# Hybrid layer: stick-breaking attention plus state-space branch, then output projection

A Trainium2 kernel in Tile, and a series of changes to it. Each change is traced through the code, then its result is given.

The kernel normalises and modulates x into h, kept as high and low halves h_hi and h_lo, and multiplies them by w_in pieces that are split the same way into whi and wlo. The state-space groups run first. Then the rounds over head pairs trace scores, scans, transposes and values, while a generator of side jobs (projections, gates, the turn to w_out, output tiles) is stepped between them by fill, side_step and more. ahead() loads weight pieces into two raw slots, splits them (once pinned, on the vector and gpsimd engines), and keeps at["wide"] and at["done"] so that only a bounded number of splits is outstanding. Once pinned[0] is set, K keeps every engine's instructions in the order in which the code traces them, and after() and tick() choose where delayed work falls in that order. Data dependencies and slot releases are tracked, so each instruction waits for the writers and readers before it that its own access conflicts with, except that between two PE instructions a data dependency gives queue order only.

## The inputs

The reference program's inputs, by name, type and shape:

~~~text
x: float32 [1, 1024, 1024]
c: float32 [1, 1024]
w_ada: float32 [1, 1024, 3072]
b_ada: float32 [1, 3072]
norm_in_gain: float32 [1, 1024]
w_in: float32 [1, 1024, 6672]
conv_w: float32 [1, 4, 1536]
conv_b: float32 [1, 1536]
dt_bias: float32 [1, 16]
a_log: float32 [1, 16]
d_skip: float32 [1, 16]
sb_norm_gain: float32 [1, 1024]
ssm_norm_gain: float32 [1, 1024]
w_out: float32 [1, 2048, 1024]
norm_f_gain: float32 [1024]
~~~

## The kernel

This version passes the check below. Parts that the changes do not touch are left out, as marked.

~~~python
from contextlib import ExitStack
import concourse.bass as bass
import concourse.tile as tile
from concourse import mybir
from concourse.masks import make_identity
from concourse._compat import with_exitstack
F32 = mybir.dt.float32
F32R = mybir.dt.float32r
AF = mybir.ActivationFunctionType
ALU = mybir.AluOpType
AX = mybir.AxisListType
P = 128
S = 1024
D = 1024
KT = 8
TB = 8
HALF = 512
DP = 6672
EPS = 1e-6
C_Q, C_K, C_V, C_Z, C_XBC, C_DT, C_ZS = 0, 1024, 2048, 3072, 4096, 5632, 5648
@with_exitstack
def hybrid_layer_kernel(
# ... lines 23 to 40 left out
):
    nc = tc.nc
    pinned = [False]
    def K(ins):
        return tc.keep_in_program_order(ins) if pinned[0] else ins
    class Engine:
        def __init__(self, eng):
            self.eng = eng
        def __getattr__(self, name):
            op = getattr(self.eng, name)
            return lambda *args, **kw: K(op(*args, **kw))
    V, A, G, SP = Engine(nc.vector), Engine(nc.scalar), Engine(nc.gpsimd), Engine(nc.sync)
    T = nc.tensor
    cp = ctx.enter_context(tc.tile_pool(name="cp", bufs=1))
    hp = ctx.enter_context(tc.tile_pool(name="hp", bufs=1))
    wp = ctx.enter_context(tc.tile_pool(name="wp", bufs=2))
    sp = ctx.enter_context(tc.tile_pool(name="sp", bufs=2))
    dr = ctx.enter_context(tc.tile_pool(name="dr", bufs=1, space=bass.MemoryType.DRAM))
    pj = ctx.enter_context(tc.tile_pool(name="pj", bufs=2, space=bass.MemoryType.PSUM))
    pz = ctx.enter_context(tc.tile_pool(name="pz", bufs=4, space=bass.MemoryType.PSUM))
    pt = ctx.enter_context(tc.tile_pool(name="pt", bufs=1, space=bass.MemoryType.PSUM))
    pv = ctx.enter_context(tc.tile_pool(name="pv", bufs=1, space=bass.MemoryType.PSUM))
    uid = [0]
    def mk(pool, tag, shape, dtype=F32, bufs=None):
        uid[0] += 1
        kw = {} if bufs is None else {"bufs": bufs}
        return pool.tile(shape, dtype, tag=tag, name=f"{tag}_{uid[0]}", **kw)
    def const(name, shape, dtype=F32):
        return cp.tile(shape, dtype, tag=name, name=name)
    def big(dtype=F32):
        return mk(sp, "big", [P, S], dtype, bufs=8)
    def duo(dtype=F32):
        return mk(sp, "be", [P, 2, S], dtype, bufs=4)
    def bank(pool, tag):
        return mk(pool, tag, [P, HALF])
    rows = mk(sp, "cbm", [P, 2, P], bufs=2)[:, 0, :]
    SP.dma_start(rows[0:8, :], c.rearrange("o (k p) -> (o k) p", p=P))
    SP.dma_start(rows[8:24, :], b_ada[:, 0:2048].rearrange("o (k p) -> (o k) p", p=P))
    SP.dma_start(rows[24:32, :], norm_in_gain.rearrange("o (k p) -> (o k) p", p=P))
    ident = const("ident", [P, P])
    make_identity(nc, ident)
# ... lines 82 to 94 left out
    def late_consts():
        tri = const("tri", [P, P])
        G.affine_select(out=tri, in_=ones, compare_op=ALU.is_ge, fill=0.0, base=0,
                        pattern=[[1, P]], channel_multiplier=-1)
        tmp4 = mk(sp, "st", [P, 4, P], bufs=2)
        trigt = tmp4[:, 0, :]
        G.affine_select(out=trigt, in_=ones, compare_op=ALU.is_gt, fill=0.0, base=0,
# ... lines 102 to 130 left out
    def run(gen):
        for _ in gen:
            pass
    def chain(*gens):
        for g_ in gens:
            yield from g_
    def weave(*parts, until_first=False):
        live = [[g_, tot, 0.0] for g_, tot in parts]
        head = live[0]
        while live if not until_first else head in live:
            it = min(live, key=lambda z: z[2] / z[1])
            try:
                it[2] += next(it[0])
            except StopIteration:
                live.remove(it)
    h_hi, h_lo = [None] * KT, [None] * KT
    def wtile(dtype, tag):
        return mk(wp, tag, [P, 544], dtype, bufs={"raw": 2, "whi": 4, "wlo": 4}[tag])
    def split(raw, n, room=None):
        hi, lo = room or (wtile(F32R, "whi")[:, :n], wtile(F32R, "wlo")[:, :n])
        if pinned[0]:
            V.tensor_copy(hi, raw[:, :n])
        else:
            A.copy(hi, raw[:, :n])
        G.tensor_tensor(lo, raw[:, :n], hi.bitcast(F32), op=ALU.subtract)
        return hi, lo
    def load_f(col, tag="raw"):
        return [load_piece(("f", col, g), tag) for g in range(2)]
    def split_f(halves):
        return [split(raw, HALF) for raw in halves]
    pieces, ready, raws = [], [], []
    at = {"split": 0, "wide": 0, "done": 0}
    row = {}
    def load_piece(piece, tag="raw"):
        kind, a, g = piece[0], piece[1], piece[2]
        raw = wtile(F32, tag)
        if kind == "f":
            src = w_in[0][g * HALF:(g + 1) * HALF, a:a + P].rearrange("(k p) f -> p k f", p=P)
            SP.dma_start(raw[:, :HALF].rearrange("p (k f) -> p k f", f=P), src)
        elif kind == "v":
            src = w_in[0][2 * g * P:2 * (g + 1) * P, C_V + a * 256:C_V + (a + 1) * 256]
            SP.dma_start(raw[:, :HALF].rearrange("p (k f) -> p k f", f=256),
                         src.rearrange("(k p) f -> p k f", p=P))
        elif kind == "g":
            SP.dma_start(raw[:, :HALF], w_ada[0][a * P:(a + 1) * P, 2048 + g * HALF:2048 + (g + 1) * HALF])
        elif kind == "b":
            SP.dma_start(raw[0:1, :HALF], b_ada[:, 2048 + g * HALF:2048 + (g + 1) * HALF])
        else:
            src = piece[3][4 * g:4 * g + 4, :, a * P:(a + 1) * P]
            SP.dma_start(raw[:, :HALF].rearrange("p (k t) -> p k t", t=P), src.rearrange("k p t -> p k t"))
        return raw[:, :HALF]
    def load_upto(n):
        while len(raws) < min(len(pieces), n):
            raws.append(load_piece(pieces[len(raws)]))
    def ahead():
        n = at["split"]
        if n == len(pieces):
            return False
        load_upto(n + 1)
        kind, a, g = pieces[n][0], pieces[n][1], pieces[n][2]
        raw = raws[n]
        if kind in "gb":
            sl = slice(g * HALF, (g + 1) * HALF)
            if kind == "b":
                gate = row["sum"][0:1, sl]
                V.tensor_tensor(gate, gate, raw[0:1, :], op=ALU.add)
            elif a == 0:
                if g == 0:
                    row["sum"] = mk(sp, "sq", [P, S], bufs=2)
                V.tensor_scalar_mul(row["sum"][:, sl], raw, cact[:, 0:1])
            else:
                V.scalar_tensor_tensor(row["sum"][:, sl], raw, cact[:, a:a + 1], row["sum"][:, sl],
                                       op0=ALU.mult, op1=ALU.add)
        else:
            if at["wide"] - at["done"] == 5:
                return False
            room = [mk(sp, "st", [P, HALF], F32R, bufs=2) for _ in range(2)] if at["wide"] % 5 == 4 else None
            ready.append(split(raw, HALF, room))
            at["wide"] += 1
        at["split"] += 1
        after(3.0, lambda: load_upto(n + 3))
        return True
    def take(n):
        while len(ready) < n:
            assert ahead()
        got = ready[:n]
        del ready[:n]
        return got
    def used(n=1):
        at["done"] += n
    def mm_f(ps, wts, k, b):
        ws = slice(k % 4 * P, (k % 4 + 1) * P)
        whi, wlo = wts[k // 4]
        for n, (w, h) in enumerate(((whi, h_hi[k]), (whi, h_lo[k]), (wlo, h_hi[k]))):
            K(T.matmul(ps, w[:, ws], h[:, b * HALF:(b + 1) * HALF],
                       start=(k == 0 and n == 0), stop=(k == KT - 1 and n == 2)))
    def inproj_f(col, evac):
        wts = take(2) if pinned[0] else split_f(load_f(col))
        for b in range(2):
            ps = bank(pj, "pj")
            for k in range(KT):
                mm_f(ps, wts, k, b)
                if pinned[0]:
                    ahead()
                    if b and k % 4 == 3:
                        used()
                yield 0.7
            evac(b, ps)
    def inproj_v(vc, with_dt, v_tiles, dt_raw):
        n = 272 if with_dt else 256
        wts = {}
        if not with_dt:
            for q, (whi, wlo) in enumerate(take(4)):
                for k in range(2):
                    wts[2 * q + k] = (whi, wlo, slice(k * n, (k + 1) * n))
        else:
            for k0 in range(0, KT, 2):
                raw = wtile(F32, "raw")
                rv = raw[:, :2 * n].rearrange("p (k f) -> p k f", f=n)
                rs = slice(k0 * P, (k0 + 2) * P)
                SP.dma_start(rv[:, :, :256], w_in[0][rs, C_V + vc * 256:C_V + (vc + 1) * 256]
                             .rearrange("(k p) f -> p k f", p=P))
                SP.dma_start(rv[:, :, 256:272], w_in[0][rs, C_DT:C_DT + 16]
                             .rearrange("(k p) f -> p k f", p=P))
                whi, wlo = split(raw, 2 * n)
                for k in range(2):
                    wts[k0 + k] = (whi, wlo, slice(k * n, (k + 1) * n))
        for i in range(TB):
            ps = bank(pj, "pj")
            ts_ = slice(i * P, (i + 1) * P)
            for k in range(KT):
                whi, wlo, ws = wts[k]
                K(T.matmul(ps[:, :n], h_hi[k][:, ts_], whi[:, ws], start=(k == 0), stop=False))
                K(T.matmul(ps[:, :n], h_hi[k][:, ts_], wlo[:, ws], start=False, stop=False))
                K(T.matmul(ps[:, :n], h_lo[k][:, ts_], whi[:, ws], start=False, stop=(k == KT - 1)))
                if not with_dt:
                    ahead()
                    if i == TB - 1 and k % 2:
                        used()
                if k == 3:
                    yield 1.4
            for j in range(2):
                A.copy(v_tiles[j][:, i * P:(i + 1) * P], ps[:, j * P:(j + 1) * P])
            if with_dt:
                V.tensor_tensor(dt_raw[:, i, :], ps[:, 256:272], dtb, op=ALU.add)
            yield 1.4
    def v_alloc():
        return [mk(sp, "v", [P, S], bufs=3) for _ in range(2)]
    xt = [None] * TB
    ssq = const("ssq", [P, TB])
    rstd = const("rstd", [P, TB])
    shc = const("shc", [P, 8])
    gsc = const("gsc", [P, 8])
    ind = const("ind", [P, 1])
    V.tensor_reduce(ind, ident.rearrange("p (q r) -> p q r", r=32)[:, :, 0], axis=AX.X, op=ALU.add)
    cact32 = mk(sp, "st", [P, KT, 32], bufs=2)
    V.tensor_copy(cact32, cact.unsqueeze(2).broadcast_to([P, KT, 32]))
    def load_x(i):
        xt[i] = big()
        SP.dma_start(xt[i], x[0, i * P:(i + 1) * P, :])
    def load_ada(k):
        pair = []
        for s in range(2):
# ... lines 294 to 296 left out
            elif n < 8:
                tag = f"h{'hl'[s]}{7 - k}"
                aw = hp.tile([P, 4, 2, P], F32, tag=tag, name=f"aw{n}")
            else:
# ... lines 301 to 303 left out
            for e in range(2):
                SP.dma_start(aw[:, :, e, :],
                             w_ada[0][4 * s * P:4 * (s + 1) * P, e * D + k * P:e * D + (k + 1) * P]
                             .rearrange("(k p) f -> p k f", p=P))
            pair.append(aw)
        return pair
    aws = [None] * KT
    first = []
    aws[0] = load_ada(0)
    for i in range(4):
        load_x(i)
    for col, tag in ((10, "raw"), (8, "wlo")):
        first.append(load_f(C_XBC + col * P, tag))
    for k in (1, 2):
        aws[k] = load_ada(k)
# ... lines 319 to 322 left out
    def norm_x(i):
        junk = mk(sp, "om", [P, 1028], bufs=2)
        A.activation(junk[:, :S], xt[i], AF.Square, accum_out=ssq[:, i:i + 1])
        A.activation(rstd[:, i:i + 1], ssq[:, i:i + 1], AF.Sqrt, scale=1.0 / D, bias=eps_t[:, 0:1])
        V.reciprocal(rstd[:, i:i + 1], rstd[:, i:i + 1])
        V.tensor_scalar_mul(xt[i], xt[i], rstd[:, i:i + 1])
# ... lines 329 to 345 left out
    def modulate(k, hb):
        if hb == 0:
            h_hi[k] = hp.tile([P, S], F32R, tag=f"hh{k}", name=f"hh{k}")
            h_lo[k] = hp.tile([P, S], F32R, tag=f"hl{k}", name=f"hl{k}")
# ... lines 350 to 357 left out
        V.tensor_copy(h_hi[k][:, sl], hf)
        (G if hb else V).tensor_tensor(h_lo[k][:, sl], hf, h_hi[k][:, sl].bitcast(F32), op=ALU.subtract)
    def mm_h(k, hb):
        ws = slice(k * P, (k + 1) * P)
        sl = slice(hb * HALF, (hb + 1) * HALF)
        for n, (w, h) in enumerate(((0, h_hi[k]), (1, h_hi[k]), (0, h_lo[k]))):
            for ps, wt in ((ps_c, first[0]), (ps_b, first[1])):
                K(T.matmul(ps[hb], wt[w][:, ws], h[:, sl],
                         start=(k == 0 and n == 0), stop=(k == KT - 1 and n == 2)))
    WARM = 24
# ... lines 368 to 411 left out
    def conv_in(u, b, ps):
        A.copy(u[:, 3 + b * HALF:3 + (b + 1) * HALF], ps)
    def conv_buf():
        u = mk(sp, "om", [P, 1028], bufs=2)
        G.memset(u[:, 0:3], 0.0)
        return u
    def conv_post(j, u, dst):
        V.tensor_scalar(dst, u[:, 3:3 + S], cw[:, 36 + j:37 + j], cw[:, 48 + j:49 + j],
                        op0=ALU.mult, op1=ALU.add)
        for tap in range(2, -1, -1):
            V.scalar_tensor_tensor(dst, u[:, tap:tap + S], cw[:, 12 * tap + j:12 * tap + j + 1],
                                   dst, op0=ALU.mult, op1=ALU.add)
        th = mk(sp, "th", [P, S], bufs=1)
        A.activation(th, dst, AF.Tanh)
        V.scalar_tensor_tensor(dst, th, 1.0, dst, op0=ALU.add, op1=ALU.mult)
    def conv_tile(j, dst):
        box = []
        def evac(b, ps):
            if b == 0:
                box.append(conv_buf())
            conv_in(box[0], b, ps)
        yield from inproj_f(C_XBC + j * P, evac)
        conv_post(j, box[0], dst)
    u_d = dr.tile([KT, P, S], F32, tag="u_d", name="u_d")
    y_d = dr.tile([KT, P, S], F32, tag="y_d", name="y_d")
# ... lines 437 to 450 left out
    def xs_tiles(js):
        for j in js:
            xs[j] = big()
            yield from conv_tile(j, xs[j])
    def bc_tiles(g):
        Cg[g] = mk(sp, "bc", [P, S], bufs=4)
        yield from conv_tile(10 + g, Cg[g])
        Bg[g] = mk(sp, "bc", [P, S], bufs=4)
        yield from conv_tile(8 + g, Bg[g])
# ... lines 460 to 470 left out
    NT = 10
# ... lines 472 to 492 left out
    acT_d = dr.tile([P, P], F32, tag="acT_d", name="acT_d")
    A.dma_start(acT_d, acT)
    run(xs_tiles(range(0, 4)))
    def ssd_group(g):
        Ct, Bt = Cg[g], Bg[g]
        st = None
        hs = slice(8 * g, 8 * g + 8)
        for ch in range(TB):
# ... lines 501 to 505 left out
            for h in range(8):
                V.tensor_scalar(m[:, h, :], abc[:, h, :], acum[:, ch, 8 * g + h:8 * g + h + 1], 0.0,
                                op0=ALU.subtract, op1=ALU.min)
            A.activation(m, m, AF.Exp)
            A.activation(abc, abc, AF.Exp)
# ... lines 511 to 520 left out
            for j in range(4):
                K(T.transpose(px[:, j * P:(j + 1) * P], xs[4 * g + j][:, ts_], ident))
            xd = mk(sp, "sq" if ch % 2 else "v", [P, 2, 8, 64], bufs=2 if ch % 2 else 3)
            V.tensor_tensor(xd[:, 0], px.rearrange("p (h r) -> p h r", r=64),
# ... lines 525 to 528 left out
            for j in range(4):
# ... lines 530 to 533 left out
                if ch > 0:
                    for e in range(2):
                        h = 2 * j + e
                        po = py[64 * e:64 * e + 64, j * P:(j + 1) * P]
                        K(T.matmul(po, st[:, h, :], abc[:, h, :], start=False, stop=True))
            for j in range(4):
                jj = 4 * g + j
                V.scalar_tensor_tensor(xs[jj][:, ts_], xs[jj][:, ts_], dcol[:, jj:jj + 1],
                                       py[:, j * P:(j + 1) * P], op0=ALU.mult, op1=ALU.add)
            if ch < TB - 1:
# ... lines 544 to 546 left out
                K(T.matmul(pst, cbm[:, 1, :], xd[:, 1].rearrange("p h r -> p (h r)"), start=True, stop=True))
                nst = mk(sp, "st", [P, 8, 64], bufs=2)
                psv = pst.rearrange("p (h r) -> p h r", r=64)
                if ch == 0:
                    V.tensor_copy(nst, psv)
                else:
                    V.tensor_tensor(nst, st, cd.unsqueeze(2).broadcast_to([P, 8, 64]), op=ALU.mult)
                    V.tensor_tensor(nst, nst, psv, op=ALU.add)
                st = nst
            yield 3.4
    def gate_ssm(j):
        box = []
        def evac(b, ps):
            if b == 0:
                box.append(mk(sp, "th", [P, S], bufs=1))
            th, sl = box[0], slice(b * HALF, (b + 1) * HALF)
            A.activation(th[:, sl], ps, AF.Tanh, scale=0.5)
            V.scalar_tensor_tensor(th[:, sl], th[:, sl], 1.0, ps, op0=ALU.add, op1=ALU.mult)
            V.tensor_tensor(xs[j][:, sl], xs[j][:, sl], th[:, sl], op=ALU.mult)
        yield from inproj_f(C_ZS + j * P, evac)
        if j == 0:
            A.activation(sq_s, xs[j], AF.Square)
        else:
            sq = mk(sp, "th", [P, S], bufs=1) if pinned[0] else mk(sp, "om", [P, 1028], bufs=2)[:, :S]
            A.activation(sq, xs[j], AF.Square)
            G.tensor_tensor(sq_s, sq_s, sq, op=ALU.add)
        G.tensor_tensor(xs[j], xs[j], cols[:, 100 + j:101 + j].broadcast_to([P, S]), op=ALU.mult)
        if pinned[0]:
            after(8.0, lambda: SP.dma_start(u_d[j], xs[j]))
        else:
            SP.dma_start(u_d[j], xs[j])
    def row_rstd(sq, eps_i, name):
        pr_ = bank(pt, "pt")
        for i in range(TB):
            K(T.matmul(pr_[:, i:i + 1], sq[:, i * P:(i + 1) * P], ones[:, 0:1], start=True, stop=True))
        r = const(name, [P, TB])
        A.activation(r, pr_[:, 0:TB], AF.Sqrt, scale=1.0 / D, bias=eps_t[:, eps_i:eps_i + 1])
        V.reciprocal(r, r)
        return r
    clock = [0.0]
    events, late = [], {"A": [], "V": []}
    credit = {"A": 0.0, "V": 0.0}
    RATE = {"A": 1.1, "V": 0.8}
    def after(delay, fn):
        events.append((clock[0] + delay, fn))
    def pop(q):
        _, fn = late[q].pop(0)
        fn()
    def tick(us):
        clock[0] += us
        for q in "AV":
            credit[q] = credit[q] + us * RATE[q] if late[q] else 0.0
            while late[q] and credit[q] >= 0.0:
                credit[q] -= late[q][0][0]
                pop(q)
        for ev in sorted((e for e in events if e[0] <= clock[0]), key=lambda e: e[0]):
            events.remove(ev)
            ev[1]()
    def flush(q, upto):
        while not upto():
            pop(q)
            credit[q] = min(credit[q], 0.0)
    sq_a_box = []
    def qk(p, box):
        parts = []
        def evac(b, ps):
            if b == 0:
                parts.extend((big(F32R), big(F32R)))
            hi, lo = parts[-2:]
            sl = slice(b * HALF, (b + 1) * HALF)
            A.copy(hi[:, sl], ps)
            V.tensor_tensor(lo[:, sl], ps, hi[:, sl].bitcast(F32), op=ALU.subtract)
        for base in (C_Q, C_K):
            yield from inproj_f(base + p * P, evac)
        box[p] = parts
    zgs = {}
    def zgate_evac(p):
        def evac(b, ps):
            if b == 0:
                zgs[p] = mk(sp, "bc", [P, S], bufs=4)
            zg = zgs[p][:, b * HALF:(b + 1) * HALF]
            A.activation(zg, ps, AF.Sigmoid)
            V.scalar_tensor_tensor(zg, zg, cols[:, 92 + p:93 + p], ps, op0=ALU.mult, op1=ALU.mult)
        return evac
    def zgate(p):
        yield from inproj_f(C_Z + p * P, zgate_evac(p))
    GROUPS = {7: ((7, 0, 512), (7, 512, 512)), 6: ((6, 0, 512), (6, 512, 384)),
              5: ((5, 0, 384), (5, 384, 384)), 4: ((4, 0, 384), (4, 384, 256)),
              3: ((3, 0, 512), (2, 0, 384)), 1: ((1, 0, 256), (0, 0, 128))}
    ROUND = (("v", 2, -1), ("s", 7, 0), ("t", 1, -1), ("t", 0, -1), ("s", 6, 0), ("v", 0, -1), ("s", 5, 0),
# ... lines 637 to 640 left out
    def scores(p, g):
        qh, ql, kh, kl = box[p]
        flush("A", lambda: not late["A"])
        n_ = seq["made"]
        flush("V", lambda: len(seq["scanned"]) >= n_ - 1)
        seq["made"] += 1
        for i in {i for i, _, _ in GROUPS[g]}:
# ... lines 648 to 651 left out
        for i, c0, cw_ in GROUPS[g]:
            zs = [bank(pz, "pz") for _ in range(2)]
            mw = max(cw_, 256)
            for n, (a, k_) in enumerate(((qh, kh), (qh, kl), (ql, kh))):
                for e in range(2):
                    r = slice(64 * e, 64 * e + 64)
                    K(T.matmul(zs[e][:, :mw], a[r, i * P:(i + 1) * P], k_[r, c0:c0 + mw],
                               start=(n == 0), stop=(n == 2)))
            parts.append((i, c0, cw_, zs))
        off = {}
        for i, _, _, _ in parts:
            off.setdefault(i, 0 if i == g else 512)
        def sigmoids(i, c0, cw_, z, e):
            W = (i + 1) * P
            last = c0 + cw_ == W
            be, om = tiles[p, i // 2][e][:, i % 2], oms[e][:, off[i] + c0:off[i] + c0 + cw_]
            A.activation(om, z[:, :cw_], AF.Sigmoid, scale=-0.125)
            A.activation(be[:, c0:c0 + cw_ - last], z[:, :cw_ - last], AF.Sigmoid, scale=0.125)
            if last:
                late["V"].append((0.75 + 1.9e-3 * (W - P), lambda: scan(i, e)))
                late["V"].append((0.25 + 0.95e-3 * W, lambda: weights(i, e)))
        def scan(i, e):
            W = (i + 1) * P
            om = oms[e][:, off[i]:off[i] + W]
            diag, rest = om[:, W - P:W][:, ::-1], om[:, 0:W - P][:, ::-1]
            V.tensor_tensor_scan(diag, diag, ident[:, ::-1], 0.0, op0=ALU.mult, op1=ALU.max)
            if i:
                V.tensor_tensor_scan(rest, rest, rest, om[:, W - P:W - P + 1],
                                     op0=ALU.mult, op1=ALU.bypass)
        def weights(i, e):
            W = (i + 1) * P
            be, om = tiles[p, i // 2][e][:, i % 2], oms[e][:, off[i]:off[i] + W]
            V.memset(be[:, W - 1:W], 0.0)
            V.tensor_tensor(be[:, :W - 1], be[:, :W - 1], om[:, 1:W], op=ALU.mult)
            seq["weights"].add((p, i, e))
            if e == 1 and i == parts[-1][0]:
                seq["scanned"].append((p, g))
        for e in range(2):
            for i, c0, cw_, zs in parts:
                cost = 0.3 + 1.6e-3 * cw_
                late["A"].append((cost, lambda i=i, c0=c0, cw_=cw_, z=zs[e], e=e: sigmoids(i, c0, cw_, z, e)))
        tick(1.8)
    bare = [False]
    def turned(p, i):
        for e in range(2):
            if (p, i, e) not in seq["weights"]:
                flush("A", lambda: (p, i, e) in seq["weights"] or not late["A"])
                flush("V", lambda: (p, i, e) in seq["weights"])
            be = tiles[p, i // 2][e][:, i % 2]
            for j0 in range(0, i + 1, 4):
                j1 = min(i + 1, j0 + 4)
                ptt = bank(pj, "pj") if bare[0] and (e + j0 // 4) % 2 else bank(pt, "pt")
                for j in range(j0, j1):
                    K(T.transpose(ptt[:, (j - j0) * P:(j - j0 + 1) * P], be[:, j * P:(j + 1) * P], ident))
                A.copy(be[:, j0 * P:j1 * P], ptt[:, :(j1 - j0) * P])
                tick(0.11 * (j1 - j0))
                fill(0.5 + 0.1 * (j1 - j0))
    def values(p, i0):
# ... lines 710 to 721 left out
        if p == 0 and hb == 1:
            sq_a_box.append(mk(sp, "sq", [P, S], bufs=2))
        sq_a = sq_a_box[0]
        if p == 0:
# ... lines 726 to 731 left out
        if hb == 0:
            after(5.0, lambda: SP.dma_start(y_d[p], zgs[p]))
        tick(0.2 * i0 + 0.4)
    def gate_row():
        gate = row["sum"]
        for b in range(2):
            sl = slice(b * HALF, (b + 1) * HALF)
            pg = bank(pj, "pj")
            K(T.matmul(pg, ones, gate[:, sl], start=True, stop=True))
            A.copy(gate[:, sl], pg)
            yield 2.1
    def outproj(w_h, w_l, evac):
        yt = take(2)
        for b in range(2):
            ps = bank(pj, "pj")
            sl = slice(b * HALF, (b + 1) * HALF)
            for k in range(KT):
                if w_l is wo_l and not w_l[k]:
                    need_k[0](k)
                yh, yl = yt[k // 4]
                ks = slice(k % 4 * P, (k % 4 + 1) * P)
                for n, (y, w) in enumerate(((yh, w_h[k]), (yh, w_l[k]), (yl, w_h[k]))):
                    K(T.matmul(ps, y[:, ks], w[:, sl], start=(k == 0 and n == 0), stop=(k == KT - 1 and n == 2)))
                ahead()
                if b and k % 4 == 3:
                    used()
                yield 0.7
            evac(sl, ps)
    t2_d = dr.tile([TB, P, D], F32, tag="t2_d", name="t2_d")
    need_k = []
    wo_h, wo_l = [None] * KT, [None] * KT
    wa_h, wa_l = [None] * KT, [None] * KT
    def turn():
        wts = take(2)
        pss = [bank(pj, "pj") for _ in range(2)]
        for b in range(2):
            for k in range(KT):
                whi = wts[k // 4][0]
                K(T.matmul(pss[b], whi[:, k % 4 * P:(k % 4 + 1) * P], h_lo[k][:, b * HALF:(b + 1) * HALF],
                           start=(k == 0), stop=False))
                if k % 2:
                    ahead()
                if k % 4 == 3:
                    yield 0.93
        raw_w = [None] * KT
        for b in range(2):
            for k in range(KT):
                w2 = wts[k // 4]
                ws = slice(k % 4 * P, (k % 4 + 1) * P)
                for n in range(2):
                    K(T.matmul(pss[b], w2[n][:, ws], h_hi[k][:, b * HALF:(b + 1) * HALF],
                               start=False, stop=(k == KT - 1 and n == 1)))
                ahead()
                if b:
                    wo_h[k] = hp.tile([P, S], F32R, tag=f"hh{k}", name=f"woh{k}")
                    if k % 4 == 3:
                        used()
                else:
                    raw_w[k] = hp.tile([P, S], F32, tag=f"hl{k}", name=f"wor{k}") if k < 7 else big()
                    SP.dma_start(raw_w[k], w_out[0][1024 + k * P:1024 + (k + 1) * P, :])
                yield 0.47
            zgate_evac(7)(b, pss[b])
        def split_k(k):
            if wo_l[k]:
                return
            wo_l[k] = hp.tile([P, S], F32R, tag=f"hl{(k + 7) % 8}", name=f"wol{k}")
            split_wout(raw_w[k], wo_h[k], wo_l[k], (A, G))
        for k in range(KT):
            after(1.0 * k, lambda k=k: split_k(k))
        need_k.append(split_k)
    def split_wout(raw, hi, lo, hi_engs):
        for g, eng in enumerate(hi_engs):
            sl = slice(g * HALF, (g + 1) * HALF)
            (A.copy if eng is A else G.tensor_copy)(hi[:, sl], raw[:, sl])
            V.tensor_tensor(lo[:, sl], raw[:, sl], hi[:, sl].bitcast(F32), op=ALU.subtract)
    def out_ssm():
        x_at = {}
        def load_x2(i):
            x_at[i] = mk(sp, "big", [P, S], bufs=8) if i < 3 else mk(sp, "bc", [P, S], bufs=4)
            SP.dma_start(x_at[i], x[0, i * P:(i + 1) * P, :])
        load_x2(0)
        for i in range(TB):
            t3 = mk(sp, "v", [P, S], bufs=3)
            def evac(sl, ps):
                V.scalar_tensor_tensor(t3[:, sl], ps, rstds["s"][:, i:i + 1], row["sum"][:, sl],
                                       op0=ALU.mult, op1=ALU.mult)
            yield from outproj(wo_h, wo_l, evac)
            t2 = x_at.pop(i)
            G.tensor_tensor(t2, t2, t3, op=ALU.add)
            after(6.0, lambda t2=t2, i=i: SP.dma_start(t2_d[i], t2))
            if i + 1 < TB:
                load_x2(i + 1)
    box, vs = {}, {0: v_cur[0], 1: v_cur[1]}
    rstds = {}
    def v_next(p):
        tl = v_alloc()
        vs[p], vs[p + 1] = tl
        yield from inproj_v(p // 2, False, tl, None)
    def rows_s():
        rstds["s"] = row_rstd(sq_s, 1, "r_s")
        yield 0.9
    SIDES = (("z0", "g4", "g5", "g6", "g7", "q1"), ("z1", "q2", "r", "v2"), ("z2", "q3", "z3"), ("q4", "v4"),
             ("z4", "q5", "z5"), ("q6", "G", "v6"), ("z6", "q7", "t7"), ("o",))
    COST = {"z": 11.2, "g": 11.2, "q": 22.4, "r": 0.9, "v": 22.4, "t": 11.3, "G": 4.2, "o": 56.0}
    gates = [("g", k, g) for k in range(KT) for g in range(2)] + [("b", 0, 0), ("b", 0, 1)]
    gens, totals = [], []
    for p, side in enumerate(SIDES):
        todo = []
        for job in side:
            what, n = job[0], int(job[1:] or 0)
            todo.append({"z": lambda n=n: zgate(n), "g": lambda n=n: gate_ssm(n), "q": lambda n=n: qk(n, box),
                         "r": rows_s, "v": lambda n=n: v_next(n), "t": turn, "G": gate_row,
                         "o": out_ssm}[what])
            starts = {"z": [C_Z + n * P], "t": [C_Z + n * P], "g": [C_ZS + n * P],
                      "q": [C_Q + n * P, C_K + n * P]}.get(what, [])
            for col in starts:
                pieces += [("f", col, g) for g in range(2)]
                if 2 <= p <= 4:
                    pieces += gates[:2]
                    del gates[:2]
            if what == "v":
                pieces += [("v", n // 2, g) for g in range(4)]
        if p == 4:
            pieces += gates
        gens.append(todo)
        totals.append(sum(COST[job[0]] for job in side))
    pieces += [("y", i, g, u_d) for i in range(TB) for g in range(2)]
    pieces += [("y", i, g, y_d) for i in range(TB) for g in range(2)]
    weave((ssd_group(0), 27.0), (chain(bc_tiles(1), xs_tiles(range(4, 8))), 62.0))
    weave((ssd_group(1), 27.0), (chain(*[gate_ssm(j) for j in range(4)], qk(0, box)), 63.0))
    load_upto(2)
    ahead(), ahead()
    pinned[0] = True
    def side_all():
        for p, todo in enumerate(gens):
            for job in todo:
                for cost in job():
                    yield p, cost / totals[p], cost
    side = side_all()
    done, upto = [0.0], [0.1]
    def side_step():
        p, share, cost = next(side)
        done[0] = max(done[0], p) + share
        tick(cost)
    def count(what, i):
        if what == "s":
            return 4.0
        if what == "v":
            return 0.0
        return 2 * sum(0.5 + 0.1 * (min(i + 1, j0 + 4) - j0) for j0 in range(0, i + 1, 4))
    PER_PAIR = sum(count(what, i) for what, i, _ in ROUND)
    raw_a = [None] * KT
    def load_a(k, raw):
        raw_a[k] = raw
        SP.dma_start(raw, w_out[0][k * P:(k + 1) * P, :])
    def split_a(k, lo):
        wa_l[k] = lo()
        split_wout(raw_a[k], wa_h[k], wa_l[k], (A, A))
    def front():
        for k in range(4):
            load_a(k, big())
        for k in range(4):
            wa_h[k] = big(F32R)
            after(6.0 + 2.0 * k, lambda k=k: split_a(k, lambda: big(F32R) if k else mk(sp, "bc", [P, S], F32R, bufs=4)))
    def back(k):
        raw, hi = duo(), duo(F32R)
        wa_h[k], wa_h[k + 1] = hi[:, 0], hi[:, 1]
        lo = []
        def place(n):
            if k == 4:
                return mk(sp, "bc", [P, S], F32R, bufs=4) if n else big(F32R)
            if not lo:
                lo.append(duo(F32R))
            return lo[0][:, n]
        for n in range(2):
            after(2.0, lambda n=n: load_a(k + n, raw[:, n]))
            after(8.0 + 2.0 * n, lambda n=n: split_a(k + n, lambda: place(n)))
    def fill(share):
        upto[0] += share / PER_PAIR
        while done[0] < (min(upto[0], 7.0 - 1e-6) if bare[0] else upto[0]):
            side_step()
    for p in range(9):
        for what, i, before in ROUND:
# ... lines 915 to 920 left out
            else:
                while p not in box:
                    side_step()
                scores(p, i)
# ... lines 925 to 928 left out
            if (p, what, i) == (6, "s", 1):
                while done[0] < 7.0 - 1e-6:
                    side_step()
                bare[0] = True
# ... lines 933 to 936 left out
    def more(us):
        left = us
        for _, _, cost in side:
            tick(cost)
            left -= cost
            if left <= 0:
                return
    more(8.0)
    r_a = row_rstd(sq_a_box[0], 0, "r_a")
    gf_b = mk(sp, "v", [P, S], bufs=3)
    after(4.0, lambda: SP.dma_start(gf_b, norm_f_gain.unsqueeze(0).broadcast_to([P, D])))
    more(1e9)
    fs = const("fs", [P, TB])
    def load_t2(i):
        t2 = mk(sp, "om", [P, 1028], bufs=2)[:, :S]
        SP.dma_start(t2, t2_d[i])
        return t2
    def run_ticking(gen):
        for cost in gen:
            tick(cost)
    t2s = {0: load_t2(0)}
    for i in range(TB):
# ... lines 959 to 962 left out
        if i < TB - 1:
            t2s[i + 1] = load_t2(i + 1)
            def evac(sl, ps):
                V.scalar_tensor_tensor(r[:, sl], ps, r_a[:, i:i + 1], row["sum"][:, sl],
                                       op0=ALU.mult, op1=ALU.mult)
                V.tensor_tensor(r[:, sl], r[:, sl], t2[:, sl], op=ALU.add)
            run_ticking(outproj(wa_h, wa_l, evac))
            def finish(r=r, sq=sq, fi=fi, i=i):
                V.reciprocal(fi, fi)
                V.scalar_tensor_tensor(r, r, fi, gf_b, op0=ALU.mult, op1=ALU.mult)
                after(3.0, lambda: SP.dma_start(out[0, i * P:(i + 1) * P, :], r))
            A.activation(sq, r, AF.Square, accum_out=fi)
            A.activation(fi, fi, AF.Sqrt, scale=1.0 / D, bias=eps_t[:, 0:1])
            after(3.0, finish)
            continue
        part = const("part", [P, 3])
        yt = take(2)
        cuts = ((0, 512), (512, 768), (768, 1024))
        for n, (c0, c1) in enumerate(cuts):
            ps = bank(pj, "pj")
            for k in range(KT):
# ... lines 984 to 1006 left out
_INS = ["x", "c", "w_ada", "b_ada", "norm_in_gain", "w_in", "conv_w", "conv_b", "dt_bias", "a_log",
        "d_skip", "sb_norm_gain", "ssm_norm_gain", "w_out", "norm_f_gain"]
_OUTS = [((1, S, D), "float32")]
def kernel(**inputs):
# ... lines 1011 to 1017 left out
    for name in _INS:
        a = _np.ascontiguousarray(inputs[name])
        arrays[f"in_{name}_dram"] = a
        args.append(nc.dram_tensor(f"in_{name}_dram", a.shape, _mybir.dt.from_np(a.dtype), kind="ExternalInput").ap())
    for i, (shape, dtype) in enumerate(_OUTS):
        dt = _mybir.dt.from_np(_np.dtype(dtype))
        args.append(nc.dram_tensor(f"out_{i}_dram", shape, dt, kind="ExternalOutput").ap())
# ... lines 1025 to 1030 left out
~~~

## The check

Each version is built for the chip and then run in the instruction-level simulator with its race detector on. The run must end, and the outputs must be finite and agree with the reference within bounds. A version can fail by a data race (a PSUM bank conflict among them), a semaphore race, a deadlock, NaN or inf, wrong values, a read of memory that it has not written, or a refusal by the build. The simulator fills memory that was never written with NaN and refuses most reads of bytes that still belong to an earlier tile. Tile gives a tile its slot at its first write; tiles of one tag take their slots in the order in which the code first writes them, while other ready work may be reordered; a deadlock over slots is found when the kernel is built.

## Change 1, to the kernel above

~~~diff
--- before.py
+++ after.py
@@ -572,7 +572,7 @@
             G.tensor_tensor(sq_s, sq_s, sq, op=ALU.add)
         G.tensor_tensor(xs[j], xs[j], cols[:, 100 + j:101 + j].broadcast_to([P, S]), op=ALU.mult)
         if pinned[0]:
-            after(8.0, lambda: SP.dma_start(u_d[j], xs[j]))
+            after(6.0, lambda: SP.dma_start(u_d[j], xs[j]))
         else:
             SP.dma_start(u_d[j], xs[j])
     def row_rstd(sq, eps_i, name):
~~~

The change shortens the delay before gate_ssm, once pinned, issues the store of xs[j] to u_d[j] from 8.0 to 6.0 on the kernel's own clock. Two things are to be checked: whether the store reads xs[j] only after the gpsimd multiply by cols has finished, and whether its earlier place in the pinned SP order leaves no wait on an instruction that itself waits behind it.

gate_ssm traces `G.tensor_tensor(xs[j], xs[j], cols[...])` before it reaches `after(6.0, ...)`. after() only appends to events; the lambda runs inside a later tick(), when the clock has moved 6.0. The store is therefore traced behind the multiply, nothing in gate_ssm writes xs[j] afterwards, and the tracked read of xs[j] makes the DMA wait for gpsimd to complete. j belongs to that one generator.

On SP, the loads that fall due between 6.0 and 8.0 now stand behind the store. The store waits for the multiply, which waits for the Square, the evac operations, the matmuls of inproj_f and the two pieces from take(2), whose raw loads were traced before. None of these needs a load behind the store. The store takes no SBUF slot. At pinning the eight "big" slots hold xs[4] to xs[7] and the four tiles of box[0]. q1 first writes two big tiles at least 5.6 after g7 ends, when xs[4] to xs[6] have their stores traced, and two more at 16.8 or later, past g7's 6.0. Every wait points backwards.

Verdict: it passes the check.

Result: the version passed the check.

## Change 2, to the kernel above

This one passes the check and is taken as given; a later change starts from it.

~~~diff
--- before.py
+++ after.py
@@ -202,13 +202,13 @@
                 V.scalar_tensor_tensor(row["sum"][:, sl], raw, cact[:, a:a + 1], row["sum"][:, sl],
                                        op0=ALU.mult, op1=ALU.add)
         else:
-            if at["wide"] - at["done"] == 5:
+            if at["wide"] - at["done"] == 4:
                 return False
-            room = [mk(sp, "st", [P, HALF], F32R, bufs=2) for _ in range(2)] if at["wide"] % 5 == 4 else None
-            ready.append(split(raw, HALF, room))
+            ready.append(split(raw, HALF))
             at["wide"] += 1
         at["split"] += 1
-        after(3.0, lambda: load_upto(n + 3))
+        while len(raws) < min(len(pieces), n + 3):
+            raws.append(load_piece(pieces[len(raws)]))
         return True
     def take(n):
         while len(ready) < n:
~~~

## Change 3, on top of change 2

~~~diff
--- before.py
+++ after.py
@@ -146,8 +146,8 @@
     h_hi, h_lo = [None] * KT, [None] * KT
     def wtile(dtype, tag):
         return mk(wp, tag, [P, 544], dtype, bufs={"raw": 2, "whi": 4, "wlo": 4}[tag])
-    def split(raw, n, room=None):
-        hi, lo = room or (wtile(F32R, "whi")[:, :n], wtile(F32R, "wlo")[:, :n])
+    def split(raw, n, lo_eng=None):
+        hi, lo = wtile(F32R, "whi")[:, :n], wtile(F32R, "wlo")[:, :n]
         if pinned[0]:
             V.tensor_copy(hi, raw[:, :n])
         else:
@@ -179,14 +179,12 @@
             src = piece[3][4 * g:4 * g + 4, :, a * P:(a + 1) * P]
             SP.dma_start(raw[:, :HALF].rearrange("p (k t) -> p k t", t=P), src.rearrange("k p t -> p k t"))
         return raw[:, :HALF]
-    def load_upto(n):
-        while len(raws) < min(len(pieces), n):
-            raws.append(load_piece(pieces[len(raws)]))
     def ahead():
         n = at["split"]
+        while len(raws) < min(len(pieces), n + 2):
+            raws.append(load_piece(pieces[len(raws)]))
         if n == len(pieces):
             return False
-        load_upto(n + 1)
         kind, a, g = pieces[n][0], pieces[n][1], pieces[n][2]
         raw = raws[n]
         if kind in "gb":
@@ -264,9 +262,9 @@
                 K(T.matmul(ps[:, :n], h_hi[k][:, ts_], wlo[:, ws], start=False, stop=False))
                 K(T.matmul(ps[:, :n], h_lo[k][:, ts_], whi[:, ws], start=False, stop=(k == KT - 1)))
                 if not with_dt:
-                    ahead()
                     if i == TB - 1 and k % 2:
                         used()
+                    ahead()
                 if k == 3:
                     yield 1.4
             for j in range(2):
@@ -752,9 +750,9 @@
                 ks = slice(k % 4 * P, (k % 4 + 1) * P)
                 for n, (y, w) in enumerate(((yh, w_h[k]), (yh, w_l[k]), (yl, w_h[k]))):
                     K(T.matmul(ps, y[:, ks], w[:, sl], start=(k == 0 and n == 0), stop=(k == KT - 1 and n == 2)))
-                ahead()
                 if b and k % 4 == 3:
                     used()
+                ahead()
                 yield 0.7
             evac(sl, ps)
     t2_d = dr.tile([TB, P, D], F32, tag="t2_d", name="t2_d")
@@ -781,7 +779,6 @@
                 for n in range(2):
                     K(T.matmul(pss[b], w2[n][:, ws], h_hi[k][:, b * HALF:(b + 1) * HALF],
                                start=False, stop=(k == KT - 1 and n == 1)))
-                ahead()
                 if b:
                     wo_h[k] = hp.tile([P, S], F32R, tag=f"hh{k}", name=f"woh{k}")
                     if k % 4 == 3:
@@ -789,20 +786,21 @@
                 else:
                     raw_w[k] = hp.tile([P, S], F32, tag=f"hl{k}", name=f"wor{k}") if k < 7 else big()
                     SP.dma_start(raw_w[k], w_out[0][1024 + k * P:1024 + (k + 1) * P, :])
+                ahead()
                 yield 0.47
             zgate_evac(7)(b, pss[b])
         def split_k(k):
             if wo_l[k]:
                 return
             wo_l[k] = hp.tile([P, S], F32R, tag=f"hl{(k + 7) % 8}", name=f"wol{k}")
-            split_wout(raw_w[k], wo_h[k], wo_l[k], (A, G))
+            split_wout(raw_w[k], wo_h[k], wo_l[k])
         for k in range(KT):
             after(1.0 * k, lambda k=k: split_k(k))
         need_k.append(split_k)
-    def split_wout(raw, hi, lo, hi_engs):
-        for g, eng in enumerate(hi_engs):
+    def split_wout(raw, hi, lo):
+        for g in range(2):
             sl = slice(g * HALF, (g + 1) * HALF)
-            (A.copy if eng is A else G.tensor_copy)(hi[:, sl], raw[:, sl])
+            G.tensor_copy(hi[:, sl], raw[:, sl])
             V.tensor_tensor(lo[:, sl], raw[:, sl], hi[:, sl].bitcast(F32), op=ALU.subtract)
     def out_ssm():
         x_at = {}
@@ -859,7 +857,6 @@
     pieces += [("y", i, g, y_d) for i in range(TB) for g in range(2)]
     weave((ssd_group(0), 27.0), (chain(bc_tiles(1), xs_tiles(range(4, 8))), 62.0))
     weave((ssd_group(1), 27.0), (chain(*[gate_ssm(j) for j in range(4)], qk(0, box)), 63.0))
-    load_upto(2)
     ahead(), ahead()
     pinned[0] = True
     def side_all():
@@ -886,7 +883,7 @@
         SP.dma_start(raw, w_out[0][k * P:(k + 1) * P, :])
     def split_a(k, lo):
         wa_l[k] = lo()
-        split_wout(raw_a[k], wa_h[k], wa_l[k], (A, A))
+        split_wout(raw_a[k], wa_h[k], wa_l[k])
     def front():
         for k in range(4):
             load_a(k, big())
~~~

The change moves raw loading to the start of ahead(), calls used() before ahead() in inproj_v and outproj, shifts ahead() in turn, and makes split_wout copy on gpsimd only. Two things are to be checked: whether all matmuls reading a whi or wlo slot are issued before ahead() refills it, and whether loading up to n + 2 needs no more than two live raw tiles.

In inproj_v the last matmuls on piece q are traced at i == TB - 1, k = 2q + 1, directly before used(). In outproj, yt[0] and yt[1] are last read at b = 1, k = 3 and 7, and in turn wts[0] and wts[1] likewise. A split runs only with at most 3 outstanding, so of the four whi and wlo slots it takes one whose piece is below at["done"]. Its matmuls are traced, and the refill waits for them.

The first ahead() loads raws[0] and raws[1], splits raws[0], then loads raws[2] into that slot. From then on, until the pieces run out, len(raws) is at["split"] + 2, so the loop at the top adds nothing and a call that returns False loads nothing. Two unread tiles meet two slots.

Both callers of split_wout now pass three arguments. G writes each half of hi before V reads it. wo_l[0] takes hl7, last read as h_lo[7] in turn's first loop, because raw_w[7] is a big tile; wo_l[k] takes hl{k - 1}, whose raw_w[k - 1] was split one step earlier.

Verdict: it passes the check.

Result: the version passed the check.

## Change 4, on top of change 3

~~~diff
--- before.py
+++ after.py
@@ -152,7 +152,7 @@
             V.tensor_copy(hi, raw[:, :n])
         else:
             A.copy(hi, raw[:, :n])
-        G.tensor_tensor(lo, raw[:, :n], hi.bitcast(F32), op=ALU.subtract)
+        (lo_eng or G).tensor_tensor(lo, raw[:, :n], hi.bitcast(F32), op=ALU.subtract)
         return hi, lo
     def load_f(col, tag="raw"):
         return [load_piece(("f", col, g), tag) for g in range(2)]
@@ -750,9 +750,9 @@
                 ks = slice(k % 4 * P, (k % 4 + 1) * P)
                 for n, (y, w) in enumerate(((yh, w_h[k]), (yh, w_l[k]), (yl, w_h[k]))):
                     K(T.matmul(ps, y[:, ks], w[:, sl], start=(k == 0 and n == 0), stop=(k == KT - 1 and n == 2)))
+                ahead()
                 if b and k % 4 == 3:
                     used()
-                ahead()
                 yield 0.7
             evac(sl, ps)
     t2_d = dr.tile([TB, P, D], F32, tag="t2_d", name="t2_d")
~~~

The change lets split run its subtraction on an optional lo_eng, defaulting to G, and puts ahead() before used() again in outproj. Two things are to be checked: whether take(2) for the next output tile always finds ahead() returning True with the limit at 4, and whether the y pieces are loaded from u_d and y_d only after the stores that write them.

outproj takes two pieces and calls used() at b = 1, k = 3 and k = 7. Suppose four splits are outstanding. At k = 3 ahead() returns False and used() leaves three; at k = 4 ahead() splits one more; at k = 7 it returns False again and used() leaves three, all in ready. The next take(2) finds them. With fewer than two ready, outstanding equals len(ready), below 4, so ahead() returns True while pieces remain, and the 32 y pieces are two for each of 16 tiles. No printed call passes lo_eng, so G still forms lo.

Past the gate pieces, a load of piece m follows the split of m - 2, which needs every piece up to m - 6 used. The first u_d load thus falls in q7, far behind g7's after(8.0). The first y_d load needs eleven used() calls in out_ssm, its sixth tile. fill is capped at 7.0 - 1e-6 from (6, "s", 1) only while bare[0] is set, and more(8.0) ticks past the 5.0 of the last y_d store before that load. The Trainium skill's DMA page says queue order does not order dependent DMAs; the tracked read of the DRAM tile supplies the wait.

Verdict: it passes the check.

Result: the version passed the check.

## Change 5, on top of change 3

~~~diff
--- before.py
+++ after.py
@@ -152,7 +152,7 @@
             V.tensor_copy(hi, raw[:, :n])
         else:
             A.copy(hi, raw[:, :n])
-        G.tensor_tensor(lo, raw[:, :n], hi.bitcast(F32), op=ALU.subtract)
+        (lo_eng or G).tensor_tensor(lo, raw[:, :n], hi.bitcast(F32), op=ALU.subtract)
         return hi, lo
     def load_f(col, tag="raw"):
         return [load_piece(("f", col, g), tag) for g in range(2)]
@@ -784,7 +784,7 @@
                     if k % 4 == 3:
                         used()
                 else:
-                    raw_w[k] = hp.tile([P, S], F32, tag=f"hl{k}", name=f"wor{k}") if k < 7 else big()
+                    raw_w[k] = hp.tile([P, S], F32, tag=f"hl{k}", name=f"wor{k}")
                     SP.dma_start(raw_w[k], w_out[0][1024 + k * P:1024 + (k + 1) * P, :])
                 ahead()
                 yield 0.47
~~~

The change gives split an optional engine for lo and loads raw_w[7] into tag hl7 rather than into a big tile. Two things are to be checked: whether h_lo[7] has its last read issued before raw_w[7] is loaded over it, and whether the slot waits among wo_l[k] in hl{(k + 7) % 8} and raw_w[k] in hl{k} form no cycle.

turn's first loop traces all 16 matmuls on h_lo, two of them on h_lo[7], before its second loop, which reads only h_hi. The load of raw_w[7] is traced in the second loop at b = 0, k = 7. It waits for matmuls that stand ahead of it, so hl7 passes to raw_w[7] correctly.

hp has bufs=1, so each hl tag is one slot, and raw_w[0] to raw_w[7] now fill all eight. split_k(0) gives wo_l[0] the tag hl7, first written by V.tensor_tensor in split_wout. That write needs raw_w[7] released, and raw_w[7] is read only by split_k(7). split_k(7) writes wo_l[7] in hl6, held by raw_w[6] until split_k(6) has read it; so it goes down to split_k(1), which writes hl0, held by raw_w[0]. raw_w[0] is released only when the subtractions of split_k(0) have run, and these are the blocked ones.

V keeps trace order, so it stops at wo_l[0]. The later V.tensor_copy calls that would read the two live raw tiles stand behind it, and SP's next raw load finds both raw slots held. So nothing can release hl7.

Verdict: it deadlocks.

Result: the version deadlocked.

~~~text
DeadlockException: Deadlock detected!
Tile wol0_8378 (needed by I-8380, InstTensorTensor from kernel.py::51) is waiting for a slot of tag 'hl7' of pool 'hp' (bufs=1); all of that tag's slots are held by wor7_8324.
Tile raw_1284_8538 (needed by I-8539, InstDMACopy from kernel.py::51) is waiting for a slot of tag 'raw' of pool 'wp' (bufs=2); all of that tag's slots are held by raw_1258_8349, raw_1261_8370.
If the tiles on a line above must be live at the same time, raise bufs= for their tag or give some of them another tag.
  line 1022, in kernel: with _tile.TileContext(nc, schedule_with_timeline_sim=True) as tc:
~~~
